# A change to a kernel

A Trainium2 kernel in Tile. Each change is traced through the code before it is run; then its result is given, and at the end why.

## The inputs

From the reference program:

~~~python
D_MODEL = 2048
BATCH = 1
SEQ = 512
DEPTH = 1
DEC_BATCH = 8
DEC_SEQ = 16
PAST_LEN = 256
CHUNK = 64
MIX_WIDTH = D_MODEL
CONV_WIDTH = MIX_WIDTH // 2
CONV_KERNEL = 31
CONV_STATE = CONV_KERNEL - 1
HG_WIDTH = MIX_WIDTH - CONV_WIDTH
HG_HEAD_DIM = 128
HG_HEADS = HG_WIDTH // HG_HEAD_DIM
HG_BLOCK = CHUNK // 4
D_FF = ((8 * D_MODEL + 767) // 768) * 256
IN_COLS = 2 * CONV_WIDTH + 4 * HG_WIDTH
SPLITS = [CONV_WIDTH, 2 * CONV_WIDTH, 2 * CONV_WIDTH + HG_WIDTH,
          2 * CONV_WIDTH + 2 * HG_WIDTH, 2 * CONV_WIDTH + 3 * HG_WIDTH]
ALPHA = (2.0 * DEPTH) ** 0.25
BETA = (8.0 * DEPTH) ** -0.25
LN_EPS = 1e-5
kernel_name = "hymba_conformer_hgrn2_stream_step"
_first_inputs = setup_inputs
_narrow_inputs = setup_inputs
~~~

The reference program's inputs, by name, type and shape:

~~~text
x_prompt: float32 [1, 512, 2048]
x_sample: float32 [8, 16, 2048]
cache_conv: float32 [1, 8, 30, 1024]
state_hgrn: float32 [1, 8, 8, 128, 128]
w_in: float32 [1, 2048, 6144]
b_in: float32 [1, 6144]
w_dw: float32 [1, 31, 1024]
b_dw: float32 [1, 1024]
conv_norm_g: float32 [1, 1024]
conv_norm_b: float32 [1, 1024]
hg_lower_bounds: float32 [2, 1024]
hg_norm_g: float32 [1, 128]
w_out: float32 [1, 2048, 2048]
ln1_g: float32 [1, 2048]
ln1_b: float32 [1, 2048]
w_gate: float32 [1, 2048, 5632]
w_up: float32 [1, 2048, 5632]
w_down: float32 [1, 5632, 2048]
ln2_g: float32 [1, 2048]
ln2_b: float32 [1, 2048]
~~~

## The kernel

This version passes the check below. Parts that the changes do not touch are left out, as marked.

~~~python
from collections import deque
from contextlib import ExitStack
import numpy as np
import concourse.bass as bass
import concourse.tile as tile
from concourse import mybir
from concourse._compat import with_exitstack
F32 = mybir.dt.float32
F32R = mybir.dt.float32r
U8 = mybir.dt.uint8
AF = mybir.ActivationFunctionType
ALU = mybir.AluOpType
AX = mybir.AxisListType
PSUM = bass.MemoryType.PSUM
P = 128
D = 2048
KD = D // P
NTOK = 640
TH = NTOK // 2
SEQ = 512
NB = 8
LB = 16
CW = 1024
CT = CW // P
TAPS = 31
HIST = TAPS - 1
HEADS = 8
DFF = 5632
FT = DFF // P
QUADS = FT // 2
PAIRS_OUT = KD // 2
DOWN = (1, 2, 6, 7, 4, 5, 3)
EARLY = 20
ALPHA = 2.0 ** 0.25
EPS = 1e-5
DEFER = 4
NORM_AT = 6
PRODUCTS = ((1, 2), (6, 7), (5, 3), (4,))
STORED = ((4,), (6, 7), (5, 3))
BUDGET = 2.5
PER_TRANSFER = 72
SHARE = 0.8
SPARE = 1.8
MIXERS = "c0 c1 h0 c2 h1 c3 c4 h2 c5 h3 c6 c7 h4 h5 h6 h7".split()
LEVELS = (2, 4, 8, 16, 32, 64)
C_BIN = 0
C_WDW = C_BIN + 48
C_BDW = C_WDW + CT * TAPS
C_CNG = C_BDW + CT
C_CNB = C_CNG + CT
C_LB = C_CNB + CT
C_NG = C_LB + 2 * HEADS
C_L1G = C_NG + 1
C_L1B = C_L1G + KD
C_L2G = C_L1B + KD
C_L2B = C_L2G + KD
NPAR = C_L2B + KD
M_ID = 0
M_ONES = M_ID + P
M_PAIRS = M_ONES + P
M_STREAM = M_PAIRS + P
NCON = M_STREAM + NB
@with_exitstack
def kernel_body(ctx, tc, xT, cacheT, s_in, w_in, w_out, w_last, w_gate, w_up, w_down,
                               params, consts, masks, yT, conv_p, hg_p, conv_s, hg_s):
    nc = tc.nc
    vec, act, pool, pe = nc.vector, nc.scalar, nc.gpsimd, nc.tensor
    cp = ctx.enter_context(tc.tile_pool(name="cp", bufs=1))
    wp = ctx.enter_context(tc.tile_pool(name="wp", bufs=3))
    xp = ctx.enter_context(tc.tile_pool(name="xp", bufs=1))
    tp = ctx.enter_context(tc.tile_pool(name="tp", bufs=4))
    sp = ctx.enter_context(tc.tile_pool(name="sp", bufs=2))
    dp = ctx.enter_context(tc.tile_pool(name="dp", bufs=1, space=bass.MemoryType.DRAM))
    psum = ExitStack()
    pg = psum.enter_context(tc.tile_pool(name="pg", bufs=2, space=PSUM))
    ph = psum.enter_context(tc.tile_pool(name="ph", bufs=2, space=PSUM))
    def psg():
        return pg.tile([P, 2, 512], F32, tag="g", name="psg")
    def psd():
        return ph.tile([P, 2, 512], F32, tag="h", name="psd")
    def psh():
        return ph.tile([P, 1024], F32, tag="h", name="psh")
    def tmp(shape=(P, NTOK)):
        return tp.tile(list(shape), F32, tag="tmp", name="tmp")
    ctx.enter_context(tc.manual_schedule(engines={mybir.EngineType.PE, mybir.EngineType.DVE, mybir.EngineType.Activation}))
    mixer = ExitStack()
    hp = mixer.enter_context(tc.tile_pool(name="hp", bufs=1))
    par = cp.tile([P, NPAR], F32, name="par")
    con = cp.tile([P, NCON], F32, name="con")
    msk = cp.tile([P, len(LEVELS), P // 2], U8, name="msk")
    def col(i):
        return par[:, i:i + 1]
    ident = con[:, M_ID:M_ID + P]
    ones = con[:, M_ONES:M_ONES + P]
    pairs = con[:, M_PAIRS:M_PAIRS + P]
    smask = con[:, M_STREAM:M_STREAM + NB]
    eps = cp.tile([P, 1], F32, name="eps")
    vec.memset(eps, EPS)
    warm = cp.tile([P, 1], F32, name="warm")
    def load_constants():
        nc.sync.dma_start(par, params)
        nc.sync.dma_start(con, consts)
        mraw = hp.tile([P, len(LEVELS), P // 2], F32, tag="s0", name="mraw")
        nc.sync.dma_start(mraw, masks)
        pool.tensor_copy(msk, mraw)
    lanes = []
    fillers = deque()
    credit = [0.0]
    def tick(budget=BUDGET):
        credit[0] = min(credit[0], 0.0) + budget
        for g in list(lanes):
            try:
                credit[0] -= next(g)
            except StopIteration:
                lanes.remove(g)
        while fillers and credit[0] > 0:
            cost = fill()
            if cost is None:
                break
            credit[0] -= cost
    def fill():
        try:
            return next(fillers[0])
        except StopIteration:
            fillers.popleft()
            return 0.0
    def finish(g):
        for _ in g:
            pass
    def part(src, hi, lo, lows=None):
        act.copy(hi, src)
        low = lambda: vec.tensor_tensor(lo, src, hi.bitcast(F32), op=ALU.subtract)
        lows.append(low) if lows is not None else low()
    def columns(w, n=4):
        hi, lo = w
        return [(hi[:, P * q:P * (q + 1)], lo[:, P * q:P * (q + 1)]) for q in range(n)]
    feed = deque()
    sources = deque()
    ready = deque()
    lows = deque()
    rings = deque([wp] * 3)
    def take(ahead=None):
        if ahead is None:
            ahead = len(rings) - 1
        while (feed or sources) and len(ready) <= ahead:
            if not sources:
                sources.append(feed.popleft()())
            src = sources.popleft()
            n = src.shape[-1]
            hi, lo = (rings[0].tile([P, 512], F32R, tag=tag, name=tag, bufs=3 if rings[0] is wp else 1)[:, :n]
                      for tag in ("hi", "lo"))
            rings.rotate(-1)
            part(src, hi, lo, lows)
            if feed:
                sources.append(feed.popleft()())
            ready.append(columns((hi, lo), n // P))
        while len(lows) > len(ready) - 1:
            lows.popleft()()
        return ready.popleft()
    def settle():
        while lows:
            lows.popleft()()
    def feed_weights(*srcs, offset=2500):
        raws = []
        def width(src):
            return src.shape[-1] * (src.shape[1] if len(src.shape) == 3 else 1)
        def raw():
            if not raws:
                with tc.high_priority(offset=offset):
                    t = wp.tile([P, 1024], F32, tag="raw", name="raw")
                    j = 0
                    for src in srcs:
                        out = t[:, j:j + width(src)]
                        if len(src.shape) == 3:
                            out = out.rearrange("p (j c) -> p j c", c=P)
                        nc.sync.dma_start(out, src)
                        j += width(src)
                raws.append(t)
            return raws[0]
        total = sum(width(src) for src in srcs)
        for j in range(0, total, 512):
            w = min(512, total - j)
            feed.append(lambda j=j, w=w: raw()[:, j:j + w])
    def split(kt, half, src, lows=None):
        t = xp.tile([P, 2, TH], F32R, tag=f"x{kt}_{half}", name="x")
        part(src, t[:, 0], t[:, 1], lows)
        return t[:, 0], t[:, 1]
    background = deque()
    since = [0]
    def mac(out, w, x, start, stop):
        since[0] += 3 * len(x)
        if since[0] >= PER_TRANSFER and background:
            since[0] = 0
            background.popleft()()
        for ps, (xh, xl) in zip(out, x):
            pe.matmul(ps, w[0], xh, start=start, stop=False)
            pe.matmul(ps, w[0], xl, start=False, stop=False)
        for ps, (xh, xl) in zip(out, x):
            pe.matmul(ps, w[1], xh, start=False, stop=stop)
    def gemm(xs, out, done, each=None):
        for u in range(4):
            ws = take()
            for q in range(4):
                kt = 4 * u + q
                mac(out, ws[q], xs[kt], kt == 0, kt == KD - 1)
            tick()
            settle()
            if u == 3:
                credit[0] -= done() or 0.0
            if each:
                each(u)
    xs = {}
    def load_x(kt):
        t = tmp()
        with tc.high_priority(offset=5000):
            nc.sync.dma_start(t, xT[:, kt])
        xs[kt] = [split(kt, h, t[:, TH * h:TH * (h + 1)]) for h in range(2)]
# ... lines 218 to 235 left out
    lbt = cp.tile([P, 5 * HEADS], F32, name="lbt")
    lm, e0, e1, lb, oml = (lbt[:, HEADS * i:HEADS * (i + 1)] for i in range(5))
    def lower_bounds():
        l0, l1 = par[:, C_LB:C_LB + HEADS], par[:, C_LB + HEADS:C_LB + 2 * HEADS]
        vec.tensor_tensor(lm, l0, l1, op=ALU.max)
        vec.tensor_tensor(e0, l0, lm, op=ALU.subtract)
        vec.tensor_tensor(e1, l1, lm, op=ALU.subtract)
        act.activation(e0, e0, AF.Exp)
        act.activation(e1, e1, AF.Exp)
        vec.tensor_tensor(e1, e0, e1, op=ALU.add)
        vec.reciprocal(e1, e1)
        vec.tensor_tensor(lb, e0, e1, op=ALU.mult)
        vec.tensor_scalar(oml, lb, -1.0, 1.0, op0=ALU.mult, op1=ALU.add)
    def log_rsqrt(dst, v):
        act.activation(dst, v, AF.Ln)
        yield 0.0
        act.activation(dst, dst, AF.Exp, scale=-0.5)
    def newton(dst, v, scr):
        vec.tensor_tensor(scr, dst, dst, op=ALU.mult)
        vec.scalar_tensor_tensor(scr, scr, -0.5, v, op0=ALU.mult, op1=ALU.mult)
        vec.scalar_tensor_tensor(dst, scr, 1.5, dst, op0=ALU.add, op1=ALU.mult)
    def both(ps):
        return ps[:, :, :TH]
    def by_half(t):
        return t.rearrange("p (h n) -> p h n", h=2)
    HALF = QUADS * P
    s_d = {i: [dp.tile([P, HALF], F32, name=f"s{i}_{p}") for p in range(PAIRS_OUT)] for i in (5, 7, 6, 3)}
    def quarter_of(p, r, c):
        return w_down[2 * p + r, :, HALF * c:HALF * (c + 1)]
    def sum_weights(out, src, accumulate):
        for j in range(2):
            o, i = (t[:, HALF // 2 * j:HALF // 2 * (j + 1)] for t in (out, src))
            if accumulate:
                background.append(lambda o=o, i=i: pool.dma_start(o, i, accum_op=ALU.add))
            else:
                background.append(lambda o=o, i=i: pool.dma_start(o, i))
    def weight_sums():
        for terms in (lambda p: [(5, quarter_of(p, 1, 0), quarter_of(p, 1, 1)),
                                 (7, quarter_of(p, 0, 0), quarter_of(p, 1, 0))],
                      lambda p: [(6, s_d[5][p], quarter_of(p, 0, 0))],
                      lambda p: [(3, s_d[6][p], quarter_of(p, 0, 1))]):
            for n in range(2):
                for p in range(PAIRS_OUT):
                    for i, *two in terms(p):
                        sum_weights(s_d[i][p], two[n], n == 1)
    mixed = {}
    def new_mixed(i):
        if i % 2 == 0:
            mixed[i // 2, "pair"] = xp.tile([P, 2, NTOK], F32, tag=f"mx{i // 2}", name="mx")
        mixed[i] = mixed[i // 2, "pair"][:, i % 2]
        return mixed[i]
    def conv_tile(c):
# ... lines 288 to 290 left out
        u = hp.tile([P, HIST + SEQ], F32, tag="u", name="u", bufs=2)
        us = hp.tile([P, NB, HIST + LB], F32, tag="us", name="us", bufs=2)
        pool.memset(u[:, :HIST], 0.0)
        hist = tmp((P, NB, HIST))
        pool.dma_start(hist, cacheT[c])
        pool.tensor_copy(us[:, :, :HIST], hist)
        def streams(ap):
            return ap.rearrange("p (b l) -> p b l", b=NB)
        def gate():
            act.activation(by_half(cv), both(pb), AF.Sigmoid, bias=col(C_BIN + CT + c))
        def glu():
            for out, a, g in ((u[:, HIST:HIST + TH], pa[:, 0, :TH], cv[:, :TH]),
                              (u[:, HIST + TH:], pa[:, 1, :SEQ - TH], cv[:, TH:SEQ]),
                              (us[:, :, HIST:], streams(pa[:, 1, SEQ - TH:TH]), streams(cv[:, SEQ:]))):
                vec.scalar_tensor_tensor(out, a, col(C_BIN + c), g, op0=ALU.add, op1=ALU.mult)
            st = tmp((P, HIST * (NB + 1)))
            pool.tensor_copy(st[:, :HIST], u[:, SEQ:])
            pool.tensor_copy(streams(st[:, HIST:]), us[:, :, LB:])
            pool.dma_start(conv_p[c], st[:, :HIST])
            pool.dma_start(conv_s[c], st[:, HIST:])
            fillers.append(conv_taps(c, u, us))
            return 1.0
        oa, ob = [pa[:, 0, :TH], pa[:, 1, :TH]], [pb[:, 0, :TH], pb[:, 1, :TH]]
        if c == 0:
            first_pair([oa, ob])
            gate()
            glu()
        else:
            gemm(xs, ob, gate)
            gemm(xs, oa, glu)
    taps_done = [0]
    def conv_taps(c, u, us):
        cv = mixed[c]
        yp, ys = cv[:, :SEQ], cv[:, SEQ:].rearrange("p (b l) -> p b l", b=NB)
        w0 = C_WDW + c * TAPS
        for j in range(TAPS):
            for y, x in ((yp, u[:, j:j + SEQ]), (ys, us[:, :, j:j + LB])):
                if j == 0:
                    vec.tensor_scalar(y, x, col(w0), col(C_BDW + c), op0=ALU.mult, op1=ALU.add)
                else:
                    vec.scalar_tensor_tensor(y, x, col(w0 + j), y, op0=ALU.mult, op1=ALU.add)
            yield 0.93
        conv_sum(c)
        taps_done[0] += 1
        yield 0.7
    csum = sp.tile([P, NTOK], F32, tag="sums", name="csum")
    def conv_sum(c):
        if c == 1:
            vec.tensor_tensor(csum, mixed[0], mixed[1], op=ALU.add)
        elif c > 1:
            vec.tensor_tensor(csum, csum, mixed[c], op=ALU.add)
    def mean_of(t, out, n):
        for i in range(0, n, TH):
            j = i // TH
            pe.matmul(out[:, 512 * j:512 * j + TH], ones, t[:, i:i + TH], start=True, stop=True)
    def conv_norm():
        yield 0.0
        mean = psh()
        mean_of(csum, mean, NTOK)
        mv, *spare = [sp.tile([P, NTOK], F32, tag=tag, name="cn") for tag in ("xr", "xr", "sums")]
        act.activation(by_half(mv), by_half_ps(mean), AF.Copy, scale=float(D // CW))
        yield 0.0
        for c in range(CT + 2):
            if c < CT:
                vec.tensor_tensor(mixed[c], mixed[c], mv, op=ALU.subtract)
            if c == 2:
                vec.tensor_copy(csum, spare[0])
            elif c > 2:
                vec.tensor_tensor(csum, csum, spare[c % 2], op=ALU.add)
            if 0 < c <= CT:
                act.activation(spare[(c - 1) % 2], mixed[c - 1], AF.Square)
            yield 1.4
        var = psh()
        mean_of(csum, var, NTOK)
        rs, (v, sc) = csum, spare
        act.activation(by_half(v), by_half_ps(var), AF.Identity, bias=eps, scale=float(D // CW))
        yield from log_rsqrt(rs, v)
        yield 0.0
        newton(rs, v, sc)
        yield 2.2
        for c in range(CT + 2):
            if c < CT:
                vec.tensor_tensor(mixed[c], mixed[c], rs, op=ALU.mult)
            if c > 1:
                vec.tensor_tensor(mixed[c - 2], mixed[c - 2], spare[c % 2], op=ALU.mult)
            if 0 < c <= CT:
                for func, out in ((AF.Sigmoid, spare[(c - 1) % 2]), (AF.Identity, mixed[c - 1])):
                    act.activation(out, mixed[c - 1], func, bias=col(C_CNB + c - 1), scale=col(C_CNG + c - 1))
            yield 1.4
    def by_half_ps(ps):
        return ps.rearrange("p (h n) -> p h n", h=2)[:, :, :TH]
    qm = hp.tile([P, NB, P], F32, name="qm")
    pool.memset(qm, 0.0)
    def silu_from(ps, dst, bias):
        sg = tmp()
        act.activation(by_half(sg), both(ps), AF.Sigmoid, bias=bias)
        vec.scalar_tensor_tensor(by_half(dst), both(ps), bias, by_half(sg), op0=ALU.add, op1=ALU.mult)
    def wide(tag):
        return sp.tile([P, NTOK], F32, tag=tag, name=tag, bufs=1)
    def blk(t, c):
        return t[:, P * c:P * (c + 1)]
    def chunks(t, n):
        return t[:, :P * n].rearrange("p (c t) -> p c t", t=P)
    def transposed(src, dst=None):
        ps = psh()
        for c in range(5):
            pe.transpose(blk(ps, c), blk(src, c), ident)
        if dst is not None:
            act.copy(dst, ps[:, :NTOK])
        return ps
    def head(h, each=None):
        nt = 2 * CT + h
        s0 = hp.tile([P, NB, P], F32, tag="s0", name="s0")
        pool.dma_start(s0, s_in[:, h].rearrange("b k v -> k b v"))
        f, k, q, late = wide("a0"), wide("a1"), wide("a2"), {}
        def out():
            ps = psg()
            return ps, [ps[:, 0, :TH], ps[:, 1, :TH]]
        def forget():
            sf = tmp()
            act.activation(by_half(sf), both(pf), AF.Sigmoid, bias=col(C_BIN + nt + HEADS))
            vec.tensor_scalar(f, sf, oml[:, h:h + 1], lb[:, h:h + 1], op0=ALU.mult, op1=ALU.add)
            vec.tensor_scalar(k, f, -1.0, 1.0, op0=ALU.mult, op1=ALU.add)
            return 0.8
        def query():
            silu_from(pq, q, col(C_BIN + nt))
            lanes.append(recurrence(h, f, k, q, s0, late))
            return 0.8
        def value():
            late["v"] = wide("a4")
            act.activation(by_half(late["v"]), both(pi), AF.Identity, bias=col(C_BIN + nt + 2 * HEADS))
        def output_gate():
            late["g"] = wide("a7")
            silu_from(pgt, late["g"], col(C_BIN + nt + 3 * HEADS))
            return 0.8
        pf, o = out()
        gemm(xs, o, forget)
        pq, o = out()
        gemm(xs, o, query)
        pi, o = out()
        gemm(xs, o, value)
        pgt, o = out()
        gemm(xs, o, output_gate, each)
    def recurrence(h, f, k, q, s0, late):
        a = wide("a3")
        def upper(t, c, m):
            return blk(t, c).rearrange("p (b two m) -> p b two m", two=2, m=m)[:, :, 1]
        ps = psh()
        for c in range(5):
            even = blk(q, c).rearrange("p (b two) -> p b two", two=2)[:, :, 0]
            pe.matmul(blk(ps, c)[:, :P // 2], blk(k, c), even, start=True, stop=True)
        fv, kv, qv = (t.rearrange("p (b two) -> p b two", two=2) for t in (f, k, q))
        vec.tensor_tensor(kv[:, :, 0:1], kv[:, :, 0:1], fv[:, :, 1:2], op=ALU.mult)
        yield -0.5
        for c in range(5):
            odd = blk(q, c).rearrange("p (b two) -> p b two", two=2)[:, :, 1]
            pe.matmul(blk(ps, c)[:, P // 2:], blk(k, c), odd, start=True, stop=True)
        by_pair = a.rearrange("p (c b two) -> p c two b", two=2, b=P // 2)
        for two in range(2):
            vec.tensor_tensor(by_pair[:, :, two], chunks(ps, 5)[:, :, P // 2 * two:P // 2 * (two + 1)],
                              pairs[:, P // 2 * two:P // 2 * (two + 1)].unsqueeze(1).to_broadcast([P, 5, P // 2]),
                              op=ALU.mult)
        tt = hp.tile([P, NTOK], F32, tag="tt", name="tt")
        t = tt[:, :NTOK // 2]
        vec.tensor_tensor(t.unsqueeze(2), fv[:, :, 0:1], fv[:, :, 1:2], op=ALU.mult)
        vec.tensor_tensor(qv[:, :, 0:1], qv[:, :, 0:1], fv[:, :, 0:1], op=ALU.mult)
        vec.tensor_tensor(qv[:, :, 1:2], qv[:, :, 1:2], t.unsqueeze(2), op=ALU.mult)
        off = NTOK // 2
        yield 0.9
        vt, kt = wide("a6"), wide("a5")
        for i, m in enumerate(LEVELS):
            if m == 16:
                transposed(late["v"], vt)
            nblk = 5 if m < LB else 4
            n = P * nblk
            ps = psh()
            for c in range(nblk):
                pe.matmul(ps[:, P // 2 * c:P // 2 * (c + 1)], blk(k, c), upper(q, c, m), start=True, stop=True)
            by_block = {"m": m, "b": P // (2 * m)}
            vec.copy_predicated(
                a[:, :n].rearrange("p (c b two m) -> p c b two m", two=2, **by_block)[:, :, :, 1],
                msk[:, i].rearrange("p (b m) -> p b m", m=m).unsqueeze(1).to_broadcast([P, nblk, P // (2 * m), m]),
                ps[:, :n // 2].rearrange("p (c b m) -> p c b m", **by_block))
            nb = n // (2 * m)
            tv = t[:, :2 * nb].rearrange("p (b two) -> p b two", two=2)
            kv = k[:, :n].rearrange("p (b two m) -> p b two m", two=2, m=m)[:, :, 0]
            qv = q[:, :n].rearrange("p (b two m) -> p b two m", two=2, m=m)[:, :, 1]
            vec.tensor_tensor(kv, kv, tv[:, :, 1:2].to_broadcast([P, nb, m]), op=ALU.mult)
            vec.tensor_tensor(qv, qv, tv[:, :, 0:1].to_broadcast([P, nb, m]), op=ALU.mult)
            t2 = tt[:, off:off + nb]
            off += nb
            vec.tensor_tensor(t2.unsqueeze(2), tv[:, :, 0:1], tv[:, :, 1:2], op=ALU.mult)
            if m == 8:
                t16 = t2
                pool.tensor_copy(stream_blocks(qm), q[:, SEQ:].rearrange("p (b l) -> p b l", b=NB))
            t = t2
            yield 0.3
        t128 = t
        vms = []
        for g in range(2):
            vm = tmp((P, 4, P))
            vec.tensor_tensor(vm, blk(vt, 4).unsqueeze(1).to_broadcast([P, 4, P]),
                               smask[:, 4 * g:4 * g + 4].unsqueeze(2).to_broadcast([P, 4, P]), op=ALU.mult)
            vms.append(vm)
        transposed(k, kt)
        yield -0.5
        pk, pks = psh(), psh()
        for c in range(4):
            pe.matmul(blk(pk, c), blk(kt, c), blk(vt, c), start=True, stop=True)
        st = hp.tile([P, 4, P], F32, tag="st", name="st")
        vec.tensor_copy(st[:, 0], blk(pk, 0))
        for c in range(1, 4):
            vec.scalar_tensor_tensor(st[:, c], st[:, c - 1], t128[:, c:c + 1], blk(pk, c),
                                     op0=ALU.mult, op1=ALU.add)
        pool.dma_start(hg_p[h], st[:, 3])
        for g in range(2):
            pe.matmul(pks[:, 512 * g:512 * (g + 1)], blk(kt, 4), vms[g], start=True, stop=True)
        yield -1.4
        po = psh()
        for c in range(5):
            pe.matmul(blk(po, c), blk(a, c), blk(vt, c), start=True, stop=c == 0)
            if 0 < c < 4:
                pe.matmul(blk(po, c), blk(q, c), st[:, c - 1], start=False, stop=True)
        for b in range(NB):
            pe.matmul(blk(po, 4), qm[:, b], s0[:, b], start=False, stop=b == NB - 1)
        for b in range(NB):
            vec.scalar_tensor_tensor(s0[:, b], s0[:, b], t16[:, 32 + b:33 + b], blk(pks, b),
                                     op0=ALU.mult, op1=ALU.add)
        pool.dma_start(hg_s[:, h].rearrange("b k v -> k b v"), s0)
        sq = tmp()
        act.activation(sq, po[:, :NTOK], AF.Square)
        yield -1.5
        sm = hp.tile([P, 3, 5], F32, tag="sm", name="sm", bufs=2)
        ms, rs, sc = sm[:, 0], sm[:, 1], sm[:, 2]
        vec.tensor_reduce(ms, chunks(sq, 5), AX.X, ALU.add)
        vec.tensor_scalar(ms, ms, 1.0 / P, EPS, op0=ALU.mult, op1=ALU.add)
        act.activation(rs, ms, AF.Sqrt)
        yield 0.8
        vec.reciprocal(rs, rs)
        newton(rs, ms, sc)
        on = tmp()
        vec.tensor_tensor(chunks(on, 5), chunks(po, 5), rs.unsqueeze(2).to_broadcast([P, 5, P]), op=ALU.mult)
        yield 1.2
        pt = transposed(on)
        mx = new_mixed(CT + h)
        vec.scalar_tensor_tensor(mx, pt[:, :NTOK], col(C_NG), late["g"], op0=ALU.mult, op1=ALU.mult)
        yield 0.3
    def stream_blocks(t):
        base = t[:, 0, :LB]
        return bass.AP(base.tensor, base.offset, [list(base.ap[0]), [P + LB, NB], [1, LB]])
    ms = {kt: [None, None] for kt in range(KD)}
    def split_mixed(kt, h):
        ms[kt][h] = split(kt, h, mixed[kt][:, TH * h:TH * (h + 1)])
    def split_early(u):
        for kt in range(4 * u, min(4 * u + 4, KD - 1)):
            split_mixed(kt, 0)
        if u == 0:
            raw = wp.tile([P, 1024], F32, tag="raw", name="raw")
            nc.sync.dma_start(raw[:, :DEFER * P], w_last)
            last_w.extend(hp.tile([P, HIST + SEQ], F32R, tag="u", name="wl", bufs=2) for _ in range(2))
            part(raw[:, :DEFER * P], *(t[:, :DEFER * P] for t in last_w))
    last_w = []
    def split_second():
        for kt in range(KD - 1):
            split_mixed(kt, 1)
            yield 0.8
# ... lines 557 to 574 left out
    for job in MIXERS[1:]:
        i = int(job[1])
        if job[0] == "h":
            if i == NORM_AT:
                while fillers:
                    fill()
                lanes.append(conv_norm())
            head(i, split_early if i == HEADS - 1 else None)
            continue
# ... lines 584 to 589 left out
    def half(t, h):
        return t[:, TH * h:TH * (h + 1)]
    def res_pair(p, h):
        return res[p][:, :, TH * h:TH * (h + 1)]
    def pair_tmp():
        return tmp((P, 2, TH))
    def accumulate(sums, t, first):
        if first:
            vec.tensor_copy(sums, t)
        else:
            vec.tensor_tensor(sums, sums, t, op=ALU.add)
    def project(h, sums):
# ... lines 602 to 604 left out
        for p in range(KD // 2):
            ps = psg()
            xr = sp.tile([P, 2, TH], F32, tag="xr", name="xr")
            pool.dma_start(xr, xT[:, 2 * p:2 * p + 2, TH * h:TH * (h + 1)])
            wait = h == 0 and 2 * p < DEFER
            for j in range(2):
# ... lines 611 to 621 left out
            if wait:
                while lanes:
                    tick(SPARE)
                split_mixed(KD - 1, 0)
# ... lines 626 to 631 left out
            for p2, ps2, xr2 in pend:
                if h == 0:
                    res[p2] = xp.tile([P, 2, NTOK], F32, tag=f"mx{p2}", name="res")
# ... lines 635 to 638 left out
    def mean_pair(sums, out):
        for j in range(2):
            pe.matmul(out, ones, sums[:, j], start=j == 0, stop=j == 1)
    def across(t):
        return t.unsqueeze(1).to_broadcast([P, 2, TH])
    h_d = [dp.tile([P, 2, NTOK], F32, name=f"h_d{p}") for p in range(KD // 2)]
    PAIRS = [0, 4, 1, 5, 2, 6, 3, 7]
    def norm1(h, sums):
# ... lines 647 to 673 left out
        def run(n=4):
            n = min(n, len(lows))
            for _ in range(n):
                lows.popleft()()
            return 0.45 * n
        def affine(p):
            r = res_pair(p, h)
            for j in range(2):
                n = 2 * p + j
                act.activation(r[:, j], r[:, j], AF.Identity, bias=col(C_L1B + n), scale=col(C_L1G + n))
                if h == 0 or n >= KD // 2:
                    hs[n][h] = split(n, h, r[:, j], lows)
            if h == 1:
                pool.dma_start(h_d[p], res[p])
        if h == 0:
            for i, p in enumerate(PAIRS):
# ... lines 690 to 715 left out
            yield run()
    def pair_sums():
        return sp.tile([P, 2, TH], F32, tag="sums", name="sums")
    for h in range(2):
        sums = pair_sums()
        project(h, sums)
        lanes.append(norm1(h, sums))
    mixer.close()
    gp = ctx.enter_context(tc.tile_pool(name="gp", bufs=5))
    rings.append(gp)
    KH = KD // 2
    b11, b21 = [hs[k][0] for k in range(KH)], [hs[KH + k][0] for k in range(KH)]
    t1, t2, t3, t4 = [], [], [], []
    def combine(k):
        lower, upper = res[k // 2][:, k % 2], res[k // 2 + KH // 2][:, k % 2]
        h11, h12, h21, h22 = half(lower, 0), half(lower, 1), half(upper, 0), half(upper, 1)
        ta, tb = pair_tmp(), pair_tmp()
        vec.tensor_tensor(ta[:, 0], h12, h11, op=ALU.subtract)
        vec.tensor_tensor(ta[:, 1], h22, ta[:, 0], op=ALU.subtract)
        vec.tensor_tensor(tb[:, 0], h22, h12, op=ALU.subtract)
        vec.tensor_tensor(tb[:, 1], ta[:, 1], h21, op=ALU.subtract)
        return ta, tb
    def combined(k, ta, tb, lows):
        m = xp.tile([P, 2, 2, TH], F32R, tag=f"mx{k // 2 + KH // 2 * (k % 2)}", name="t12")
        part(ta, m[:, 0], m[:, 1], lows)
        t1.append((m[:, 0, 0], m[:, 1, 0]))
        t2.append((m[:, 0, 1], m[:, 1, 1]))
        m = sp.tile([P, 2, TH], F32R, tag=f"a{k}", name="t3", bufs=1)
        part(tb[:, 0], m[:, 0], m[:, 1], lows)
        t3.append((m[:, 0], m[:, 1]))
        t4.append(split(k, 1, tb[:, 1], lows))
    later = deque()
    def follow(budget=SHARE):
        while later and budget > 0:
            cost, f = later.popleft()
            f()
            budget -= cost
    def product(out, x, s):
        for q, c in enumerate(take()):
            k = 4 * s + q
            mac([out], c, [x[k]], k == 0, k == KH - 1)
        settle()
        follow()
    def early(store):
        ps = psg()
        for s in range(2):
            product(ps[:, 0, :TH], b11, s)
            product(ps[:, 1, :TH], b21, s)
            if s == 0:
                tick()
        t = pair_sums()
        def first():
            act.copy(t[:, 0], ps[:, 0, :TH])
        def second():
            vec.tensor_tensor(t[:, 1], t[:, 0], ps[:, 1, :TH], op=ALU.add)
            pool.dma_start(store, t)
        later.extend([(SHARE, first), (0.4, second)])
        tick()
    def feed_quad(wq, stored):
        for s in range(2):
            a, mixes = {}, {}
            def mix(x, y, op):
                t = gp.tile([P, 512], F32, tag="S", name="S")
                vec.tensor_tensor(t, x, y, op=op)
                return t
            def raw(name, s=s, a=a):
                if not a:
                    with tc.high_priority(offset=2500):
                        for i in range(2):
                            t = wp.tile([P, 1024], F32, tag="raw", name="raw")
                            nc.sync.dma_start(t, wq[s, i])
                            a[f"1{i + 1}"], a[f"2{i + 1}"] = t[:, :512], t[:, 512:]
                return a[name]
            def s1(name, mixes=mixes, raw=raw):
                mixes[1] = mix(raw("21"), raw("22"), ALU.add)
                return raw(name)
            def s2(mixes=mixes, raw=raw):
                mixes[2] = mix(mixes[1], raw("11"), ALU.subtract)
                return mixes[2]
            forms = {
                1: lambda raw=raw: raw("11"),
                2: lambda s1=s1: s1("12"),
                6: s2,
                7: lambda raw=raw: mix(raw("11"), raw("21"), ALU.subtract),
                5: lambda mixes=mixes: mixes[1],
                3: lambda raw=raw, mixes=mixes: mix(raw("12"), mixes[2], ALU.subtract),
                4: (lambda s1=s1: s1("22")) if stored else lambda raw=raw: raw("22"),
            }
            for i in sum(STORED if stored else PRODUCTS, ()):
                feed.append(forms[i])
    banks = [psg, psd]
    def quad(stored, c11, c12, c21, c22, upper, lower):
        groups = PRODUCTS if stored is None else STORED
        bank = {}
        for group in groups:
            banks.reverse()
            ps = banks[0]()
            bank.update((i, ps[:, n, :TH]) for n, i in enumerate(group))
        operand = {1: b11, 2: b21, 3: b22, 4: t4, 5: t1, 6: t2, 7: t3}
        u, u2 = pair_sums(), pair_sums()
        p1 = u[:, 0]
        def add(out, x, i, op=ALU.add):
            return 0.4, lambda: vec.tensor_tensor(out, x, bank[i], op=op)
        sums = {
            2: [(0.0, lambda: act.copy(p1, bank[1])), add(c11, p1, 2)],
            7: [add(u[:, 1], p1, 6), add(u2[:, 0], u[:, 1], 7)],
            3: [add(c22, u2[:, 0], 5), add(u2[:, 1], u[:, 1], 5), add(c12, u2[:, 1], 3), (0.7, upper)],
        }
        sums.setdefault(4 if stored is None else 7, []).append(add(c21, u2[:, 0], 4, ALU.subtract))
        if stored is not None:
            pool.dma_start(p1, stored[:, 0])
            pool.dma_start(c11, stored[:, 1])
        for s in range(2):
            for i in sum(groups, ()):
                product(bank[i], operand[i], s)
                if s == 1:
                    later.extend(sums.get(i, []))
                    for f in after:
                        f()
        later.append((0.7, lower))
    act_d = [dp.tile([P, 2, NTOK], F32, name=f"act_d{j}") for j in range(QUADS)]
    t2_d = [dp.tile([P, 2, TH], F32, name=f"t2_d{jj}") for jj in range(QUADS // 2)]
    def swiglu(j):
        stored = early_d[2 * j:2 * j + 2] if 2 * j < EARLY else [None, None]
        g = [sp.tile([P, NTOK], F32, tag="xr", name="gu") for _ in range(2)]
        def silu(e):
            sg = tmp()
            act.activation(sg, g[e], AF.Sigmoid)
            later.append((0.7, lambda: vec.tensor_tensor(g[e], g[e], sg, op=ALU.mult)))
        quad(stored[0], half(g[0], 0), half(g[0], 1), half(g[1], 0), half(g[1], 1),
             lambda: silu(0), lambda: silu(1))
        v = [tmp() for _ in range(2)]
        def store(e):
            vec.tensor_tensor(g[e], g[e], v[e], op=ALU.mult)
            pool.dma_start(act_d[j][:, e], g[e])
        if j == QUADS - 1:
            after.append(begin)
        quad(stored[1], half(v[0], 0), half(v[0], 1), half(v[1], 0), half(v[1], 1),
             lambda: store(0), lambda: store(1))
    spaces = deque([("x", k) for k in (*range(4), *range(8, 12))] + [("a", k) for k in range(4)] +
                   [("y", k) for k in (*range(8, 12), *range(4))] + [("x", k) for k in (*range(4, 8), *range(12, 16))] +
                   [("a", k) for k in range(4, 8)] + [("y", k) for k in (*range(12, 16), *range(4, 8))])
    ops = {i: [] for i in DOWN}
    progress = [-1, 0, 0]
    def space():
        kind, k = spaces[0]
        spaces.rotate(-1)
        if kind == "a":
            return sp.tile([P, 2, TH], F32R, tag=f"a{k}", name="b", bufs=1)
        return xp.tile([P, 2, TH], F32R, tag=f"x{k}_{int(kind == 'y')}", name="b")
    def loads(i, jj):
        parts = {1: ("11",), 2: ("21",), 6: ("22", "12", "11"), 7: ("22", "12"), 4: ("t2", "21"),
                 5: ("12", "11"), 3: ("22",)}[i]
        out = []
        tags = [("tmp", "pre")[jj % 4 < 2]] if i == DOWN[0] else [("pre", "xr")[jj % 4 > 1]] if len(parts) == 1 else \
            ["pre", "xr", "tmp"]
        if i == DOWN[-1]:
            tags = ["pre"]
        for tag, name in zip(tags, parts):
            if tag == "pre":
                t = gp.tile([P, 2, TH], F32, tag="pre", name="pre", bufs=2)
            elif tag == "xr":
                t = sp.tile([P, 2, TH], F32, tag="xr", name="pre2")
            else:
                t = pair_tmp()
            if name == "t2":
                pool.dma_start(t, t2_d[jj])
            else:
                pool.dma_start(t, half3(act_d[jj + QUADS // 2 * (int(name[0]) - 1)], int(name[1]) - 1))
            out.append(t)
        return out
    def half3(t, h):
        return t[:, :, TH * h:TH * (h + 1)]
    def prepare(i):
        nth = DOWN.index(i)
        got, coming = deque(), iter(range(QUADS // 2))
        def more(n):
            while len(got) < n and (k := next(coming, None)) is not None:
                got.append(loads(i, k))
        ahead = 4 if i in (1, 2) else 2
        more(ahead)
        yield None
        for jj in range(QUADS // 2):
            more(ahead)
            t, *others = got.popleft()
            if i == 6:
                b12, b11_ = others
                vec.tensor_tensor(b12, b12, b11_, op=ALU.subtract)
                yield 0.85
            for o in others[:1]:
                vec.tensor_tensor(t, t, o, op=ALU.subtract)
                yield 0.85
            if i == 6:
                pool.dma_start(t2_d[jj], t)
            while nth and (progress[0] < nth - 1 or jj > 8 and progress[0] == nth - 1 and
                           (progress[1] < PAIRS_OUT - 1 or progress[2] < 2)):
                yield None
            hi, lo = space(), space()
            act.copy(hi, t)
            yield None
            vec.tensor_tensor(lo, t, hi.bitcast(F32), op=ALU.subtract)
            ops[i].extend((hi[:, e], lo[:, e]) for e in range(2))
            yield 0.85
    def begin():
        if not fillers:
            fillers.append(prepare(DOWN[0]))
        fill()
    def down_weights(i, p, j, n):
        w = {1: lambda: quarter_of(p, 0, 0), 2: lambda: quarter_of(p, 0, 1), 4: lambda: quarter_of(p, 1, 1)}
        return (w[i]() if i in w else s_d[i][p])[:, P * j:P * (j + n)]
    def runs(i):
        if i == DOWN[0]:
            return [(range(q, q + 4), [(j, min(4, QUADS - j)) for j in range(0, QUADS, 4)]) for q in (0, 4)]
        return [((p,), [(j, min(8, QUADS - j)) for j in range(0, QUADS, 8)]) for p in range(PAIRS_OUT)]
    def feed_down(i):
        for group, turns in runs(i):
            for j, n in turns:
                step = 2 if n == 4 else 1
                for p in group[::step]:
                    feed_weights(*(down_weights(i, p + e, j, n) for e in range(step)))
    acts = []
    early_d = []
    after = []
    for wq, stored in products:
        feed_quad(wq, stored)
    for i in DOWN:
        feed_down(i)
    for i in range(EARLY):
        early_d.append(dp.tile([P, 2, TH], F32, name=f"early{i}"))
        early(early_d[i])
    while lanes:
        tick()
    b22 = [hs[KH + k][1] for k in range(KH)]
# ... lines 949 to 951 left out
    def quarter(p, r, h):
        return res[p][:, r, TH * h:TH * (h + 1)]
    def down(i, done, between=None):
# ... lines 955 to 959 left out
        for group, turns in runs(i):
            for p in group:
                bank[p] = one_bank()
                if i == DOWN[0]:
                    res[p] = xp.tile([P, 2, NTOK], F32, tag=f"mx{p}", name="res")
                    nc.sync.dma_start(res[p], h_d[p])
            for j0, n in turns:
                for p in group:
# ... lines 968 to 981 left out
                    if j == QUADS:
                        later.extend(done(p, bank[p]))
    def one_bank():
        return pd.tile([P, 512], F32, tag="d", name="psd")[:, :TH]
    def add(out, x, i=ALU.add, cost=0.5):
        return cost, lambda: vec.tensor_tensor(out, out, x, op=i)
    def twice(x):
        return x.unsqueeze(1).to_broadcast([P, 2, TH])
    def lower(p):
        return res[p][:, 1].rearrange("p (h t) -> p h t", h=2)
    def done1(p, x):
        two = res[p].rearrange("p r (h t) -> p r h t", h=2)
        return [(0.85, lambda r=r, op=op: vec.scalar_tensor_tensor(two[:, r], two[:, r], ALPHA, twice(x),
                                                                   op0=ALU.mult, op1=op))
                for r, op in ((0, ALU.add), (1, ALU.subtract))]
    def done2(p, x):
        return [add(quarter(p, 0, 0), x)]
    def done6(p, x):
        return [add(lower(p), twice(x), cost=0.85), add(quarter(p, 0, 1), x, ALU.subtract)]
    def done7(p, x):
        return [add(lower(p), twice(x), ALU.subtract, cost=0.85)]
    sums0 = []
    def done4(p, x):
        if p == 0:
            sums0.append(pair_sums())
        return [add(quarter(p, 1, 0), x, ALU.subtract),
                (0.85, lambda: accumulate(sums0[0], res_pair(p, 0), p == 0))]
    first = []
    def done5(p, x):
        if p == 0:
            first.append(sp.tile([P, 2, TH], F32, tag="xr", name="first"))
        return [add(quarter(p, 1, 1), x), add(quarter(p, 0, 1), x, ALU.subtract),
                (0.5, lambda: accumulate(first[0][:, 0], quarter(p, 1, 1), p == 0))]
    def pivot():
        mean = one_bank()
        pe.matmul(mean, ones, first[0][:, 0], start=True, stop=True)
        m = first[0][:, 1]
        act.activation(m, mean, AF.Copy, scale=2.0)
        yield 0.0
        for p in range(PAIRS_OUT):
            r = res_pair(p, 1)
            vec.tensor_tensor(r, r, across(m), op=ALU.subtract)
            yield 0.85
# ... lines 1025 to 1055 left out
    def norm2(h, stat, sums, squares):
# ... lines 1057 to 1066 left out
        else:
            for p in (1, 4):
                centred(p, h, pool, m)
            for p in mine[:3]:
                centred(p, h, vec, m)
# ... lines 1072 to 1081 left out
        for p in (1, 4):
            normed(p, h, pool, rs)
        for i, p in enumerate(mine):
            if i + 3 < len(mine):
# ... lines 1086 to 1090 left out
    def centred(p, h, eng, m):
        r = res_pair(p, h)
        eng.tensor_tensor(r, r, across(m), op=ALU.subtract)
    def normed(p, h, eng, rs):
        r = res_pair(p, h)
        eng.tensor_tensor(r, r, across(rs), op=ALU.mult)
    def scaled(p, h, second=None):
        r = res_pair(p, h)
        for j in range(2):
            n = 2 * p + j
            g, b = col(C_L2G + n), col(C_L2B + n)
            if j and second is not None:
                second.tensor_scalar(r[:, j], r[:, j], g, b, op0=ALU.mult, op1=ALU.add)
            else:
                act.activation(r[:, j], r[:, j], AF.Identity, bias=b, scale=g)
        nc.sync.dma_start(yT[2 * p:2 * p + 2, :, TH * h:TH * (h + 1)].rearrange("n p t -> p n t"), r)
    follow(1e9)
    psum.close()
    pd = ctx.enter_context(tc.tile_pool(name="pd", bufs=8, space=PSUM))
    for i, done in zip(DOWN, (done1, done2, done6, done7, done4, done5)):
        down(i, done)
        if i == 4:
            follow(1e9)
            lanes.append(norm2_first(sums0[0]))
    follow(1e9)
    lanes.append(pivot())
    sums, squares = pair_sums(), pair_sums()
    stat = []
    def total(j, terms, start, stop):
        for i, t in enumerate(terms):
            pe.matmul(stat[0][j], ones, t, start=start and i == 0, stop=stop and i == len(terms) - 1)
    def square(out, x):
        return 0.0, lambda: act.activation(out, x, AF.Square)
    def done3(p, x):
        r = quarter(p, 0, 1)
        if p == PAIRS_OUT - 1:
            last.append((r, x))
            return []
        pair, sq = res_pair(p, 1), pair_tmp()
        return [add(r, x), square(sq, pair), (0.85, lambda: accumulate(sums, pair, p == 0)),
                (0.85, lambda: accumulate(squares, sq, p == 0))]
    last = []
    def most():
        r, sq = quarter(PAIRS_OUT - 1, 1, 1), tmp((P, TH))
        act.activation(warm, eps, AF.Ln)
        act.activation(sq, r, AF.Square)
        def sum_up():
            stat.append([one_bank(), one_bank()])
            for j, t, partial in ((0, r, sums), (1, sq, squares)):
                total(j, [partial[:, 0], partial[:, 1], t], True, False)
        return sum_up
    rest = []
    down(DOWN[-1], done3, deque([lambda: None, lambda: None, lambda: rest.append(most()),
                                 lambda: None, lambda: rest.pop()()]))
    (r, x), sq = last[0], tmp((P, TH))
    vec.tensor_tensor(r, r, x, op=ALU.add)
    act.activation(sq, r, AF.Square)
    total(0, [r], False, True)
    total(1, [sq], False, True)
    lanes.append(norm2(1, stat[0], sums, squares))
    while lanes:
        tick()
def _layout(inp):
    f = lambda a: np.ascontiguousarray(a)
    x = np.concatenate([inp["x_prompt"].reshape(SEQ, D), inp["x_sample"].reshape(NB * LB, D)], axis=0)
    def tiles(w):
        n = w.shape[1] // P
        return f(w.reshape(2, 8, P, n, P).transpose(3, 2, 0, 1, 4).reshape(n, P, 2, 1024))
    def quads(w):
        return f(w.reshape(2, 2, 4, P, QUADS, 2, P).transpose(4, 1, 0, 3, 5, 2, 6).reshape(QUADS, 2, 2, P, 1024))
    def cols(v):
        return v.reshape(-1, P).T
# ... lines 1163 to 1180 left out
    return {
        "xT": f(x.reshape(NTOK, KD, P).transpose(2, 1, 0)),
        "cacheT": f(inp["cache_conv"][0].reshape(NB, HIST, CT, P).transpose(2, 3, 0, 1)),
        "s_in": f(inp["state_hgrn"][0]),
        "w_in": tiles(inp["w_in"][0]),
        "w_out": tiles(inp["w_out"][0]),
# ... lines 1187 to 1194 left out
_OUTS = [("yT", (KD, P, NTOK)), ("conv_p", (CT, P, HIST)), ("hg_p", (HEADS, P, P)),
         ("conv_s", (CT, P, NB * HIST)), ("hg_s", (NB, HEADS, P, P))]
def kernel(**inputs):
    import concourse.bacc as bacc
# ... lines 1199 to 1201 left out
    args = [nc.dram_tensor(n, a.shape, mybir.dt.from_np(a.dtype), kind="ExternalInput").ap()
            for n, a in arrays.items()]
    args += [nc.dram_tensor("o_" + n, s, F32, kind="ExternalOutput").ap() for n, s in _OUTS]
# ... lines 1205 to 1209 left out
    return (np.ascontiguousarray(y[:SEQ]).reshape(1, SEQ, D),
            np.ascontiguousarray(y[SEQ:]).reshape(NB, LB, D),
            np.ascontiguousarray(cvp.reshape(CW, HIST).T).reshape(1, 1, HIST, CW),
            np.ascontiguousarray(hgp).reshape(1, 1, HEADS, P, P),
            np.ascontiguousarray(cvs.reshape(CW, NB, HIST).transpose(1, 2, 0)).reshape(1, NB, HIST, CW),
            np.ascontiguousarray(hgs).reshape(1, NB, HEADS, P, P))
~~~

## The check

Each version is built for the chip and then run in the instruction-level simulator with its race detector on. The run must end, and the outputs must be finite and agree with the reference within bounds. A version can fail by a data race, a semaphore race, a deadlock, NaN or inf, wrong values, a read of memory that it has not written, or a refusal by the build. The simulator fills memory that was never written with NaN and refuses most reads of bytes that still belong to an earlier tile. Tile gives a tile its slot at its first write; tiles of one tag take their slots in the order in which the code first writes them, while other ready work may be reordered; a deadlock over slots is found when the kernel is built.

## Change 1, to the kernel above

~~~diff
--- before.py
+++ after.py
@@ -82,7 +82,7 @@
         return ph.tile([P, 1024], F32, tag="h", name="psh")
     def tmp(shape=(P, NTOK)):
         return tp.tile(list(shape), F32, tag="tmp", name="tmp")
-    ctx.enter_context(tc.manual_schedule(engines={mybir.EngineType.PE, mybir.EngineType.DVE, mybir.EngineType.Activation}))
+    ctx.enter_context(tc.manual_schedule(engines={mybir.EngineType.PE, mybir.EngineType.DVE, mybir.EngineType.Activation, mybir.EngineType.Pool}))
     mixer = ExitStack()
     hp = mixer.enter_context(tc.tile_pool(name="hp", bufs=1))
     par = cp.tile([P, NPAR], F32, name="par")
@@ -400,8 +400,6 @@
         return ps
     def head(h, each=None):
         nt = 2 * CT + h
-        s0 = hp.tile([P, NB, P], F32, tag="s0", name="s0")
-        pool.dma_start(s0, s_in[:, h].rearrange("b k v -> k b v"))
         f, k, q, late = wide("a0"), wide("a1"), wide("a2"), {}
         def out():
             ps = psg()
@@ -414,7 +412,7 @@
             return 0.8
         def query():
             silu_from(pq, q, col(C_BIN + nt))
-            lanes.append(recurrence(h, f, k, q, s0, late))
+            lanes.append(recurrence(h, f, k, q, late))
             return 0.8
         def value():
             late["v"] = wide("a4")
@@ -431,7 +429,9 @@
         gemm(xs, o, value)
         pgt, o = out()
         gemm(xs, o, output_gate, each)
-    def recurrence(h, f, k, q, s0, late):
+    def recurrence(h, f, k, q, late):
+        s0 = hp.tile([P, NB, P], F32, tag="s0", name="s0")
+        pool.dma_start(s0, s_in[:, h].rearrange("b k v -> k b v"))
         a = wide("a3")
         def upper(t, c, m):
             return blk(t, c).rearrange("p (b two m) -> p b two m", two=2, m=m)[:, :, 1]
~~~

### Trace

1. The diff, hunk by hunk.
   - Hunk 1 adds Pool to the engines of `manual_schedule`. Every `pool.` compute op, and every `pool.dma_start` issued from that queue, then keeps code order.
   - Hunk 2 drops the `s0` tile (tag `s0`, pool `hp`, one slot) and its load from the top of `head`.
   - Hunk 3 drops the `s0` argument in `query`.
   - Hunk 4 puts tile and load at the start of `recurrence`, which is a generator, so they are traced at its first `next`.

2. Names and shapes of `s0`. Readers are `pe.matmul(blk(po, 4), qm[:, b], s0[:, b]...)`, the `scalar_tensor_tensor` over `s0[:, b]`, and the `hg_s` store. All sit in `recurrence`, after the load and under the same local name. Shape [128, 8, 128] and dtype are unchanged, and space does not grow. This closes.

3. Does `s0` of head h+1 ask for its single slot before head h has released it? Segments of `recurrence`: 1 ends at the first `yield -0.5`, 2 at `yield 0.9`, 3 to 8 are the six LEVELS, 9 makes `vms`, 10 makes `pk`, 11 updates `s0` and stores `hg_s`; 12 to 14 finish the norm. `query` is the `done` of the second gemm and runs after that gemm's last tick. Gemms three and four give 8 ticks, segments 1 to 8. The next head's first two gemms give 8 more: 9 to 14 and the StopIteration, all before its own `query`. So the `hg_s` store of h precedes the load for h+1 in code, even for h4 h5 h6 h7. At the old place, the load at the top of `head` would have preceded segment 11. The move closes that cycle.

4. `qm`: `pool.tensor_copy(stream_blocks(qm), ...)` runs in segment 5, long after the previous head's matmuls in segment 11. All its dependences point backward in code.

5. `u` in `conv_tile`: the memset is the first write of a two-slot tag whose release is `conv_taps` of c-2. Lines 288 to 290 and 584 to 589, where a guard on `taps_done` could stand, are left out; nothing is concluded.

6. Later phases, where Pool order is also fixed now. In `quad`, with `stored` set, the code emits `pool.dma_start(p1, stored[:, 0])` and `pool.dma_start(c11, stored[:, 1])` before any product. In the first quad of `swiglu(j)`, `c11` is `half(g[0], 0)`, and `g` is two tiles of tag `xr` in `sp`, which has `bufs=2`. This DMA is the first write of the new `g[0]`, so it needs an `xr` slot.

7. Who releases those slots? For `swiglu(j-1)` both slots hold its `g[0]` and `g[1]`. Their last reader is in `store(e)`: `pool.dma_start(act_d[j][:, e], g[e])`, on the same Pool queue. `store(0)` and `store(1)` are `upper` and `lower` of that call's second quad.

8. When are they traced? STORED order is 4, 6, 7, 5, 3. At s = 1 the last product is 3: `product` runs its `follow()` first, then `later.extend(sums.get(3))` adds three adds and `(0.7, upper)`, and after the loop `later.append((0.7, lower))`. No follow comes after that inside `quad` or `swiglu`. So `swiglu(j-1)` returns with both stores untraced.

9. Take j = 1 (2·1 < EARLY = 20, so stored). Its `quad` emits p1 and the `c11` DMA at once; the first `follow()` comes only within the first `product`. Pool code order becomes: load new `g[0]` of j = 1, then later `store(0)`, `store(1)` of j = 0. The load waits for an `xr` slot; both slots wait for DMAs queued behind that load on Pool. With Pool free, the scheduler could put the stores first; with hunk 1 it cannot.

10. Could something break it? Either old tile would do, but both need their stores. Lines 949 to 951, presumably around the calls of `swiglu`, are left out; only a full drain of `later` there would help, and the printed drain `follow(1e9)` stands just before `psum.close()`. The same pattern recurs for j = 2 to 9.

11. `p1` itself uses tag `sums`, released by DVE ops traced later. Those do not need the blocked Pool load, so that wait alone is not a cycle. The `prepare` loads refill slots consumed in an earlier trip.

12. Weighing: the `s0` move is sound, but fixed Pool order makes the `g[0]` load wait on stores behind it. That is a slot cycle on every schedule, which the build should find. The forecast is a deadlock; the unseen loop lines and the `u` guard leave the remaining doubt.

Verdict before the run: it deadlocks (chance of passing: 8 in 100).

### Result

The version deadlocked.

~~~text
DeadlockException: Deadlock detected!
Tile res_22965 (needed by I-22966, InstDMACopy from kernel.py::965) is waiting for a slot of tag 'mx0' of pool 'xp' (bufs=1); all of that tag's slots are held by t12_11258.
Tile res_23478 (needed by I-23479, InstDMACopy from kernel.py::965) is waiting for a slot of tag 'mx4' of pool 'xp' (bufs=1); all of that tag's slots are held by t12_11300.
Tile res_22968 (needed by I-22969, InstDMACopy from kernel.py::965) is waiting for a slot of tag 'mx1' of pool 'xp' (bufs=1); all of that tag's slots are held by t12_11532.
Tile res_23481 (needed by I-23482, InstDMACopy from kernel.py::965) is waiting for a slot of tag 'mx5' of pool 'xp' (bufs=1); all of that tag's slots are held by t12_11574.
Tile res_22971 (needed by I-22972, InstDMACopy from kernel.py::965) is waiting for a slot of tag 'mx2' of pool 'xp' (bufs=1); all of that tag's slots are held by t12_11806.
Tile res_23484 (needed by I-23485, InstDMACopy from kernel.py::965) is waiting for a slot of tag 'mx6' of pool 'xp' (bufs=1); all of that tag's slots are held by t12_11848.
Tile res_22974 (needed by I-22975, InstDMACopy from kernel.py::965) is waiting for a slot of tag 'mx3' of pool 'xp' (bufs=1); all of that tag's slots are held by t12_12080.
Tile res_23487 (needed by I-23488, InstDMACopy from kernel.py::965) is waiting for a slot of tag 'mx7' of pool 'xp' (bufs=1); all of that tag's slots are held by t12_12122.
Tile gu_12776 (needed by I-12784, InstDMACopy from kernel.py::827) is waiting for a slot of tag 'xr' of pool 'sp' (bufs=2); all of that tag's slots are held by gu_12368, gu_12369.
Tile raw_13112 (needed by I-13113, InstDMACopy from kernel.py::786) is waiting for a slot of tag 'raw' (without tag= or offset=, a tile's tag is its name) of pool 'wp' (bufs=3); all of that tag's slots are held by raw_12908, raw_13013, raw_13015.
[cut]
~~~

## Trying a fix

Step 9 found this fault: `gu_12776`, first written by I-12784 (kernel.py::827), needs an `xr` slot while `gu_12368` and `gu_12369` hold both. The `res` and `raw` lines are other waits; the message is cut. The stored loads must follow the earlier stores in Pool's code order.

~~~diff
--- before.py
+++ after.py
@@ -824,6 +824,6 @@
         sums.setdefault(4 if stored is None else 7, []).append(add(c21, u2[:, 0], 4, ALU.subtract))
         if stored is not None:
-            pool.dma_start(p1, stored[:, 0])
-            pool.dma_start(c11, stored[:, 1])
+            later.append((0.0, lambda: pool.dma_start(p1, stored[:, 0])))
+            later.append((0.0, lambda: pool.dma_start(c11, stored[:, 1])))
         for s in range(2):
             for i in sum(groups, ()):
~~~

`later` is first in, first out: both loads now trace after the previous `upper` and `lower`, and before this quad's adds, so every `xr`, `sums` and `tmp` holder they need is released earlier in Pool's order. No tile is added. In the second quad the `tmp` order becomes two `sg`, then `v[0]`, which four slots allow. The `prepare` loads reuse consumed slots. The remaining risk lies in Pool work in the left-out down and norm lines, which the deadlock could have hidden. Chance of passing: 84 in 100.

The patched version passed the check.

The run confirms that, with both loads in `later`, the build orders everything and the outputs agree; the patched version was not run on a chip. The patch cures the fault and keeps Pool order and the `s0` move. It gives up the loads' early issue ahead of the quad's first product. The risk named for the left-out down and norm lines did not appear. One sentence before the run needs a correction: of the slots held by tiles of earlier quads that the loads wait for, only the `xr` slots are released on Pool, by the `act_d` stores. In the stored quads the `sums` and `tmp` tiles of the earlier quads are last read by ops on other engines, which do not wait for the new loads.

## Why change 1 failed

The rule is that, on a queue held to code order, a DMA that first writes a tile cannot wait for a slot whose release stands later on that same queue. Here the release is issued by a deferred lambda, so its place in the order is where `follow()` runs it. Before the change Pool was not among the engines of `manual_schedule`, so ready stores could be scheduled ahead of a load that was traced first.

On a chip. The build stops while the instructions are being ordered, so no program exists and nothing reaches a chip.

The trace in hindsight. The forecast of a deadlock was right, and steps 6 to 9 decided it. Step 10 overstates one point: a drain of `later` that ran only as far as `store(0)` would already free one `xr` slot, so a full drain was not the only help. Its range j = 2 to 9 is a reading of the code, for calls that the build did not get past j = 1 to reach. Steps 5 and 10 leaned on left-out lines. The stop shows that nothing there drained `later` in time. The failure alone does not settle the guard on `u`; the patched version keeps Pool order, so it builds with that code.

To carry over. When an engine's queue is fixed to code order, check each instruction on it that first writes a tile: at least one slot of that tag must be free, or be released without needing anything that stands later on that queue, whether directly or through another engine. Count deferred lambdas where they run.
